# A change to a kernel

A Trainium2 kernel in raw Bass. Each change is traced through the code before it is run; then its result is given, and at the end why.

## The inputs

From the reference program:

~~~python
D_MODEL = 1024
BATCH = 1
SEQ = 512
DEPTH = 1
DEC_BATCH = 8
DEC_SEQ = 8
PAST_LEN = 2048
PAGE_SIZE = 128
HEAD_DIM = 64
D_ATTN = D_MODEL // 2
N_HEADS = D_ATTN // HEAD_DIM
N_KV_HEADS = N_HEADS // 4
GQA_GROUP = N_HEADS // N_KV_HEADS
KV_DIM = N_KV_HEADS * HEAD_DIM
N_BRANCH = 3
CMP_LEN = 32
CMP_STRIDE = 16
CMP_HIDDEN = HEAD_DIM
SEL_BLOCK = 64
N_SEL = 16
WINDOW = 512
ROT_DIM = HEAD_DIM // 4
ROPE_THETA = 500000.0
D_CONV = D_MODEL - D_ATTN
CONV_W = 3
D_MIX = D_ATTN + D_CONV
D_FF = ((8 * D_MODEL + 3 * 256 - 1) // (3 * 256)) * 256
N_IN = D_ATTN + 2 * N_BRANCH * KV_DIM + N_BRANCH * N_HEADS + 3 * D_CONV
Q_BLOCK = 64
EPS = 1e-6
NEG_INF = -1e30
SEL_BONUS = 1e3
kernel_name = 'hymba_nsa_shortconv_adaln_step'
~~~

The reference program's inputs, by name, type and shape:

~~~text
x_prompt: float32 [1, 512, 1024]
x_sample: float32 [8, 8, 1024]
cache_k_cmp: float32 [1, 160, 128, 2, 64]
cache_v_cmp: float32 [1, 160, 128, 2, 64]
cache_k_slc: float32 [1, 160, 128, 2, 64]
cache_v_slc: float32 [1, 160, 128, 2, 64]
state_k_win: float32 [1, 8, 512, 2, 64]
state_v_win: float32 [1, 8, 512, 2, 64]
state_conv: float32 [1, 8, 2, 512]
page_table: int32 [8, 16]
c_prompt: float32 [1, 1024]
c_sample: float32 [8, 1024]
w_ada: float32 [1, 1024, 6144]
b_ada: float32 [1, 6144]
ln1_g: float32 [1, 1024]
w_in: float32 [1, 1024, 2840]
q_norm_g: float32 [1, 64]
k_norm_g: float32 [1, 3, 64]
pe_cmp: float32 [1, 32, 64]
w_ck1: float32 [1, 2048, 64]
w_ck2: float32 [1, 64, 64]
w_cv1: float32 [1, 2048, 64]
w_cv2: float32 [1, 64, 64]
w_conv: float32 [1, 3, 512]
attn_out_g: float32 [1, 512]
conv_out_g: float32 [1, 512]
w_o: float32 [1, 1024, 1024]
ln2_g: float32 [1, 1024]
w_gu: float32 [1, 1024, 5632]
w_down: float32 [1, 2816, 1024]
~~~

## The kernel

This version passes the check below. Parts that the changes do not touch are left out, as marked.

~~~python
from contextlib import ExitStack
import concourse.bass as bass
import numpy as np
from concourse import mybir
ALU = mybir.AluOpType
ACT = mybir.ActivationFunctionType
AX = mybir.AxisListType.X
F32 = mybir.dt.float32
F32R = mybir.dt.float32r
I32 = mybir.dt.int32
U32 = mybir.dt.uint32
D = 1024
SEQ, NB, NQ = 512, 8, 8
TS = NB * NQ
TOK = SEQ + TS
HALF = TOK // 2
HD, NH, NKV, G = 64, 8, 2, 4
PAST = 2048
CH = PAST // 16
NC = CH - 1
PCH = SEQ // 16
PNC = PCH - 1
NF = 2816
NFT = NF // 128
# ... lines 25 to 30 left out
WR = 4
CR = 4
TM = [128, 128, 128, 128, TS]
# ... lines 34 to 37 left out
TQ, TKC, TVC, TKS, TVS, TKW, TVW, TG, TEND = 0, 512, 640, 768, 896, 1024, 1152, 1280, 1304
C_ID, C_P8, C_ROPE, C_ROPEC, C_CAUS, C_CMB, C_CM01, C_NEW, C_WIN, C_OVL, C_TRI, C_ONE, C_END = np.cumsum(
# ... lines 40 to 45 stand in the diff
NFAST = len(FAST)
# ... lines 47 to 93 left out
    for gp in range(4):
# ... lines 95 to 106 left out
def plan_banks():
    start, ring, wide, low_ring, extra = [], [], [], [], []
# ... lines 109 to 122 left out
    for n in range(3):
        for m in range(4):
            ring += [("cv", n, m, h) for h in range(2)]
            if n == 2:
# ... lines 127 to 132 left out
                if m in (2, 3):
                    ring.append(("cmp", 14 + m))
# ... lines 135 to 156 stand in the diff
        ring += [("PT", gp, i) for i in range(6)]
# ... lines 158 to 164 stand in the diff
            low_ring += [("pS", s, k) for k in range(2)]
# ... lines 166 to 179 left out
    before = len(ring)
# ... lines 181 to 189 left out
    last = [(("hT", 4, 0), 5)] + [(key, (6, 7, 2, 3, 4, 0, 1, 5)[i % 8]) for i, key in enumerate(keys)]
    last += [(("dn", n, t), b) for n, banks in enumerate(((5, 6, 7, 2, 3), (4, 0, 1, 5, 6))) for t, b in zip(DN_ORDER, banks)]
# ... lines 192 to 198 stand in the diff
            b = banks[i % len(banks)]
            at[k] = (b, used[b])
            used[b] += 1
# ... lines 202 to 210 stand in the diff
    return c
def decoder_kernel(nc, a, o):
    at = plan_banks()
    chunks = plan_weights()
    chunk_of = {k: i for i, (k, _) in enumerate(chunks)}
    with ExitStack() as ctx:
        place = {}
        def sb(name, cols, dt=F32, parts=128):
            place[name] = -(-nc.sbuf_base // 32) * 32
            return ctx.enter_context(nc.sbuf_tensor(name, [parts, cols], dt))
# ... lines 221 to 223 left out
        def sem(name):
            return ctx.enter_context(nc.semaphore(name))
        bank = [ctx.enter_context(nc.psum_tensor(f"bank{i}", [128, 512], F32)) for i in range(8)]
        bank_filled = [sem(f"bank_filled{i}") for i in range(8)]
        bank_free = [sem(f"bank_free{i}") for i in range(8)]
# ... lines 229 to 235 stand in the diff
        ppTc = hbuf[0:PNC, 1024:2048].rearrange("p (h n) -> p h n", h=8)
        proj = sb("proj", 6 * 4 * HALF)
        pj = proj[:, 0:5 * TEND].rearrange("p (t n) -> p t n", t=5)
# ... lines 239 to 243 left out
        cring = arena[:, 0:CR * 2048].rearrange("p (r n) -> p r n", r=CR)
        xin = [arena[:, c:c + D] for c in (2048, 3072, 5120, 6144, 7168)]
        xnb = arena[:, 0:2048].rearrange("p (s n) -> p s n", s=2)
        late = arena[:, CR * 2048:NFT * TOK]
        hcT = late[:, 0:4 * TOK].rearrange("p (f n) -> p f n", f=4)
        ssb, wsb = late[:, 0:2112], late[:, 2112:2688]
# ... lines 250 to 259 left out
        qblk = uvT[:, 1024:1536]
        csb, ctb, cpx = uvT[:, 1668:1668 + NC], uvT[0:NC, 1800:1928], uvT[0:NC, 1928:2056]
# ... lines 262 to 270 left out
        mem = sb("mem", 4 * TOK + 2048 + 7168)
        vTt = mem[:, 0:4 * TOK]
# ... lines 273 to 278 stand in the diff
        kcT = [att[:, c:c + 128] for c in (4096, 4224, 4352, 4480, 4608, 4736, 3712, 3840, 3968)]
        kcm = att[:, 4864:6016].rearrange("p (b n) -> p b n", b=9)
        vcm = att[:, 6016:7168].rearrange("p (b n) -> p b n", b=9)
# ... lines 282 to 287 left out
        winb = mem[:, 4 * TOK:4 * TOK + 2048]
        selb = sb("selb", 512)
        wnd = winb.rearrange("p (x b n) -> p x b n", x=2, b=2)
# ... lines 291 to 303 left out
        small = sb("small", 256)
# ... lines 305 to 311 left out
        orows = uvT[:, 0:4 * 192]
# ... lines 313 to 319 stand in the diff
        pcp = pct[:, :].rearrange("p (h n) -> p h n", h=8)
        epst = sb("epst", 1)
        ident = cst[:, C_ID:C_ID + 128]
# ... lines 323 to 357 left out
        kcP = pairs_at("kcP", proj, spare + 256, 64)[:, :].rearrange("p (y n) -> p y n", y=2)
# ... lines 359 to 380 left out
        (ident_loaded, consts_loaded, gains_loaded, c_loaded, comp_w_loaded, comp_k_loaded, bias_loaded, conv_state_loaded,
         pages_loaded, pages_spread, turned) = (
            sem(n) for n in ("ident_loaded", "consts_loaded", "gains_loaded", "c_loaded", "comp_w_loaded", "comp_k_loaded",
                             "bias_loaded", "conv_state_loaded", "pages_loaded", "pages_spread", "turned"))
# ... lines 385 to 391 stand in the diff
            sem(n) for n in ("xin_loaded", "rows_back", "rows_out", "stored", "kvc_stored"))
        x1_out, x1_first_out, x1_back, slot_high, slot_low, made, seg_sum, seg_mid, seg_last, seg_high, seg_low, first_silu, second_silu, t_made, c22_made, gu_done = (
            sem(n) for n in ("x1_out", "x1_first_out", "x1_back", "slot_high", "slot_low", "made", "seg_sum", "seg_mid", "seg_last", "seg_high", "seg_low",
                             "first_silu", "second_silu", "t_made", "c22_made", "gu_done"))
        dve_step, act_step = sem("dve_step"), sem("act_step")
        (cleared, scrow_ready, x_square, x_root, xn_ready, hT_ready, u_end_ready, y_ready, y_square, y_inv,
         vT_ready, v_scaled, half_ready, pre_ready, silu_ready, nrm_square, nrm_root, nrm_done, gate_exp, gates_ready,
# ... lines 399 to 410 stand in the diff
            b, n = at[key]
            if n:
                eng.wait_ge(bank_free[b], n)
        def want_filled(eng, key):
            b, n = at[key]
            eng.wait_ge(bank_filled[b], n + 1)
        def want_emptied(eng, key):
            b, n = at[key]
            eng.wait_ge(bank_free[b], n + 1)
        def fills(ins, key):
            ins.then_inc(bank_filled[at[key][0]], 1)
        def frees(ins, key):
            ins.then_inc(bank_free[at[key][0]], 1)
# ... lines 424 to 428 left out
        def weights(pe, key):
            i = chunk_of[key]
# ... lines 431 to 440 stand in the diff
# ... lines 441 to 444 left out
        def high(copy, dst, src):
            return copy(dst, src)
# ... lines 447 to 547 left out
        def _(sp):
# ... lines 549 to 624 left out
# ... lines 625 to 631 stand in the diff
# ... lines 632 to 646 left out
# ... lines 647 to 653 stand in the diff
# ... lines 654 to 716 left out
        def _(pool):
            want_emptied(pool, ("pages",))
            def constants_load():
                pool.dma_start(cst[:, C_ROPE:C_END], a["consts"][:, C_ROPE:C_END]).then_inc(consts_loaded, 16)
                pool.dma_start(gains[:, 0:64], a["q_norm_g"].to_broadcast([128, 64])).then_inc(consts_loaded, 16)
                for i in range(3):
# ... lines 723 to 730 stand in the diff
                                   ).then_inc(win_loaded[x], 16)
            for i, (name, b) in enumerate(caches):
                if i >= CR:
                    pool.wait_ge(turned, i - CR + 1)
                for n in range(4):
                    pool.indirect_dma_start(cring[:, slot_of(i), 512 * n:512 * n + 512], None,
                                            a[name].rearrange("l n (c i s) k d -> (l n c i) (s k d)", i=4, s=4),
                                            bass.IndirectOffsetOnAxis(idq[:, 8 * n + b:8 * n + b + 1], 0)
# ... lines 739 to 758 stand in the diff
                if gp == 0:
# ... lines 760 to 768 stand in the diff
                    at0, cols = (2 * l + y) * 32 * 512, slice(512 * y, 512 * y + 512)
                    pool.dma_start(gbc[:, 0, cols], bass.AP(g_rows.tensor, at0, [[0, 128], [1, 512]])).then_inc(gates_in, 16)
# ... lines 771 to 830 left out
        def _(act):
# ... lines 832 to 868 left out
                act.copy(half[:, :, 0:m], ps(("pre", u))[64:128, 0:2 * n].rearrange("p (k c) -> p k c", k=2)[:, :, 1:n]
                         ).then_inc(half_ready, 1)
# ... lines 871 to 956 left out
                    frees(act.copy(hcT[:, m, HALF * h:HALF * h + HALF], ps(("cv", 0, m, h))[:, 0:HALF]), ("cv", 0, m, h))
            for j in range(9, 12):
                high_job1(j)
            def turned_blocks(i):
                want_filled(act, ("kct", i))
                nb, m = (4, NC) if i < 2 else (1, PNC)
                for b in range(4 * i, 4 * i + nb):
                    c0 = 128 * (b - 4 * i)
                    ins = act.copy(kcT[b][:, 0:m], ps(("kct", i))[:, c0:c0 + m])
                frees(ins, ("kct", i))
# ... lines 967 to 969 left out
            def cmp_turned(gp):
                want_filled(act, ("cPT", gp))
                if gp:
                    want_filled(act, ("cO", gp - 1))
# ... lines 974 to 983 stand in the diff
# ... lines 984 to 986 left out
                if m == 1:
# ... lines 988 to 992 left out
                    act.activation(gat[0:TS, 96:120], pj[0:TS, 4, TG:TEND], ACT.Exp, scale=-1.0).then_inc(gate_exp, 1)
                if m == 2:
# ... lines 995 to 1007 stand in the diff
            def queries_high(t):
                want_filled(act, ("qP", t))
                high(act.copy, qP[t][:, 0], ps(("qP", t))[:, :].rearrange("p (g n) -> p g n", g=4)).then_inc(qp_high, 1)
            def prompt_keys_high():
# ... lines 1012 to 1023 stand in the diff
                frees(act.activation(yrs[:, HALF * h:HALF * h + HALF], ps(("yss", h))[:, 0:HALF], ACT.Sqrt,
# ... lines 1025 to 1040 stand in the diff
                    queries_high(0)
                act.wait_ge(s_min, 2 * gp + 1)
                for c0, c1, col in ((0, 1024, 114), (1024, 2112, 119)):
                    act.activation(ssb[:, c0:c1], ssb[:, c0:c1], ACT.Exp, bias=small[:, 112:113], scale=-1.0,
# ... lines 1045 to 1057 stand in the diff
                want_filled(act, ("pO", t))
# ... lines 1059 to 1214 left out
                frees(act.activation(dst, ps(("gp", i))[:, 0:HALF], ACT.Silu), ("gp", i))
# ... lines 1216 to 1273 left out
        def _(dve):
# ... lines 1275 to 1285 left out
            def evac(key, dst, src):
                want_filled(dve, key)
                frees(dve.tensor_copy(dst, src), key)
# ... lines 1289 to 1298 left out
            frees(dve.scalar_tensor_tensor(idx[:, :], ps(("chunks",))[:, 0:NB], 8.0, cst[:, C_P8:C_P8 + 1].to_broadcast([128, NB]),
                                           ALU.mult, ALU.add), ("chunks",))
# ... lines 1301 to 1317 left out
                frees(dve.tensor_tensor(dst, ps(("ada", g))[:, :], dst, ALU.add), ("ada", g))
# ... lines 1319 to 1356 left out
                                        ps(("pre", u))[0:64, 0:2 * n].rearrange("p (k c) -> p k c", k=2)[:, :, 0:m], ALU.add),
                      ("pre", u))
            turn_chunks(0)
            for u in range(16):
# ... lines 1361 to 1364 left out
                if u == 0:
                    evac(("cT",), cT[:, :].rearrange("p (k r) -> p k r", r=32)[:, :, 0:9],
                         ps(("cT",))[:, 0:72].rearrange("p (k r) -> p k r", r=9))
# ... lines 1368 to 1377 stand in the diff
                    x_normed(0)
# ... lines 1379 to 1436 left out
            def norm_inverse(group):
                c0, c1 = norm_cols(group)
                dve.wait_ge(nrm_root, group + 1)
                link(dve.reciprocal(hss[:, c0:c1], hrt[:, c0:c1]))
            def norm_apply(i):
                name, P, n, t0, nt, nh, gain = NORMS[i]
                v = norm_view(i)
                rs = hss[0:P, NORM_COL[i]:NORM_COL[i] + n].rearrange("p (t h) -> p t h", t=nt).unsqueeze(3).to_broadcast([P, nt, nh, 64])
                link(dve.tensor_tensor(v, v, rs, ALU.mult))
                gn = gains[0:P, 64 * gain:64 * gain + 64].unsqueeze(1).unsqueeze(1).to_broadcast([P, nt, nh, 64])
                link(dve.tensor_tensor(v, v, gn, ALU.mult))
                if name == "kcm":
                    cs = cst[0:P, C_ROPEC:C_ROPEC + 16].unsqueeze(1).to_broadcast([P, nt, 16])
                else:
                    cs = cst[0:P, C_ROPE + 16 * t0:C_ROPE + 16 * (t0 + nt)].rearrange("p (t c) -> p t c", t=nt)
                cos, sin = (cs[:, :, x:x + 8].unsqueeze(2).to_broadcast([P, nt, nh, 8]) for x in (0, 8))
                x1, x2 = v[:, :, :, 0:8], v[:, :, :, 8:16]
                r = [nrm_room[i // 11][1][0:P, 8 * n * j:8 * n * j + 8 * n].rearrange("p (t h d) -> p t h d", t=nt, h=nh) for j in range(4)]
                dve.tensor_tensor(r[0], x1, cos, ALU.mult)
                dve.tensor_tensor(r[1], x2, sin, ALU.mult)
                dve.tensor_tensor(r[2], x2, cos, ALU.mult)
                link(dve.tensor_tensor(r[3], x1, sin, ALU.mult))
                dve.tensor_tensor(x1, r[0], r[1], ALU.subtract)
                dve.tensor_tensor(x2, r[2], r[3], ALU.add).then_inc(nrm_done, 1)
                dve.wait_ge(nrm_done, i + 1)
# ... lines 1462 to 1512 left out
            def cmp_scores(gp):
                key = ("cS", gp)
                want_filled(dve, key)
                if gp:
                    want_filled(dve, ("cPT", gp - 1))
                frees(dve.tensor_tensor_reduce(csb, ps(key)[:, 0:NC], cst[:, C_CAUS:C_CAUS + NC], -QS, 3e38, ALU.add, ALU.min,
                                               small[:, 100:101]), key)
# ... lines 1520 to 1523 left out
            def cmp_groups(gp):
                want_emptied(dve, ("cPT", gp))
                link(dve.tensor_reduce(cpg, ctb.rearrange("p (a g q) -> p a q g", a=4, g=4), AX, ALU.add))
                dve.tensor_copy(cpx.rearrange("p (a g q) -> p a g q", a=4, g=4), cpg.unsqueeze(2).to_broadcast([NC, 4, 4, 8])
                                ).then_inc(c_group, 1)
            def cmp_importance(gp):
                key = ("imp", gp)
                want_filled(dve, key)
                frees(dve.tensor_scalar(imps[:, :], ps(key)[:, 1:31], LIFT, None, ALU.mult), key)
# ... lines 1533 to 1562 left out
            for m in range(4):
# ... lines 1564 to 1578 left out
                if m == 2:
# ... lines 1580 to 1585 left out
                    for z in (gat[:, 0:96], gat[0:TS, 96:120]):
# ... lines 1587 to 1593 stand in the diff
                z = yrs[:, 144 * i:144 * i + 144]
                link(dve.reciprocal(z, z))
            def scale_conv(m):
# ... lines 1597 to 1620 stand in the diff
                mb = cst[:, C_CMB + PNC * t:C_CMB + PNC * (t + 1)].unsqueeze(1).to_broadcast([128, 4, PNC])
# ... lines 1622 to 1648 left out
            def queries_low(t):
                dve.wait_ge(qp_high, t + 1)
                frees(low(dve, qP[t][:, 1], ps(("qP", t))[:, :].rearrange("p (g n) -> p g n", g=4), qP[t][:, 0]), ("qP", t))
# ... lines 1652 to 1703 stand in the diff
                    cmp_masked(0)
                    cmp_shifted()
# ... lines 1706 to 1722 stand in the diff
                link(dve.reciprocal(small[:, 116:118], small[:, 114:116]))
# ... lines 1724 to 1954 left out
                frees(dve.tensor_tensor(dst, gated, ps(("gp", i))[:, 0:HALF], ALU.mult), ("gp", i))
# ... lines 1956 to 2079 left out
        def _(pe):
            def turn(dst, src):
                P = src.shape[0]
                return pe.transpose(dst, src, ident[0:P, 0:P])
# ... lines 2084 to 2102 left out
            def ada_step(g, kk):
                key = ("ada", g)
                if kk == 0:
                    want_free(pe, key)
                w = weights(pe, ("ada", g, kk))
                for j in range(4):
                    ins = pe.matmul(ps(key)[32 * j:32 * j + 32, :], cT[:, 32 * kk:32 * kk + 32], w[:, j, :],
                                    start=kk == 0, stop=kk == 7)
                if kk == 7:
                    fills(ins, key)
                else:
                    ins.then_inc(ada_read, 1)
# ... lines 2115 to 2173 left out
            fills(turn(ps(("chunks",))[:, 0:NB], ptf), ("chunks",))
# ... lines 2175 to 2233 left out
            def turn_blocks(i):
                pe.wait_ge(nrm_done, 12 if i == 2 else 11)
                key = ("kct", i)
                want_free(pe, key)
                for b in range(4 * i, min(4 * i + 4, 9)):
                    m = NC if b < 8 else PNC
                    c0 = 128 * (b - 4 * i)
                    ins = turn(ps(key)[:, c0:c0 + m], kcm[0:m, b, :])
                fills(ins, key)
            def cmp_scores(gp):
                key = ("cS", gp)
                want_free(pe, key)
                for b in range(2):
                    bb = 2 * gp + b
                    ins = pe.matmul(ps(key)[64 * b:64 * b + 64, 0:NC], qblk[:, 64 * bb:64 * bb + 64], kcT[bb][:, 0:NC],
                                    start=True, stop=True)
                fills(ins, key)
# ... lines 2251 to 2255 left out
            def cmp_values(gp):
                key = ("imp", gp)
                want_free(pe, key)
                pe.wait_ge(c_group, gp + 1)
                fills(pe.matmul(ps(key)[:, 0:32], cpx, cst[0:NC, C_OVL:C_OVL + 32],
                                start=True, stop=True), key)
# ... lines 2262 to 2270 stand in the diff
                for m in range(4):
# ... lines 2272 to 2280 left out
                    if n == 2:
# ... lines 2282 to 2296 left out
                            compress_second(14 + m)
# ... lines 2298 to 2304 stand in the diff
            for m in range(4):
                ins = turn(ps(("ulast",))[0:18, 128 * m:128 * m + 128], ulast[:, 18 * m:18 * m + 18])
            fills(ins, ("ulast",))
            want_free(pe, ("kTn",))
# ... lines 2309 to 2336 stand in the diff
                for b in range(2):
                    bb = 2 * gp + b
# ... lines 2339 to 2354 left out
            def values(gp):
                for i in range(6):
                    want_emptied(pe, ("PT", gp, i))
                for x in range(2):
# ... lines 2359 to 2364 left out
                    if x:
                        vv = [wnd[:, 1, b, :].rearrange("p (s n) -> p s n", s=4) for b in range(2)]
                        pp, ns, vc = pTw, 4, TVW
                    else:
# ... lines 2369 to 2380 stand in the diff
            def turn_prompt_keys():
# ... lines 2382 to 2409 left out
            def prompt_scores(s):
# ... lines 2411 to 2417 left out
                for j, g in enumerate(gs):
                    side_by_side([ps(("pS", s, k))[:, w * j:w * j + w] for k in range(NKV)], t, g,
# ... lines 2420 to 2428 stand in the diff
                    last = pe.matmul(ps(key)[:, 0:HALF], cst[:, C_ONE:C_ONE + 128], hcT[:, m, HALF * h:HALF * h + HALF],
                                     start=m == 0, stop=m == 3)
# ... lines 2431 to 2466 stand in the diff
                values(gp)
# ... lines 2468 to 2692 left out
    arrays, ins, outs = {}, {}, {}
# ... lines 2694 to 2697 left out
        ins[name] = nc.dram_tensor(f"in_{name}", x.shape, _mybir.dt.from_np(x.dtype), kind="ExternalInput").ap()
# ... lines 2699 to 2703 left out
~~~

## The check

Each version is built for the chip and then run in the instruction-level simulator with its race detector on. The run must end, and the outputs must be finite and agree with the reference within bounds. A version can fail by a data race, a semaphore race, a deadlock, NaN or inf, wrong values, a read of memory that it has not written, or a refusal by the build. The simulator fills memory that was never written with NaN and refuses most reads of bytes that still belong to an earlier tile. The race detector takes semaphore waits and drains, with what follows from them, as order. Queue order serves between TensorE's matmuls and transposes, except in the row-tile case below; on another engine it does not order a compute instruction's write after an earlier compute instruction's read, whatever the distance. It also counts as data races, when nothing orders them, two engines on one PSUM bank and 32-partition quadrant, reads included; two matmuls from different row tiles of one tiling mode into one bank and quadrant; and two Pool instructions in which different Q7 cores both read or both write the same 16 partitions, the cores being counted from each operand's start partition. A wait on an engine's compute instruction covers its earlier compute instructions. Most reads of SBUF or PSUM bytes last written under another tensor's name are refused, padding included.

## Change 1, to the kernel above

~~~diff
--- before.py
+++ after.py
@@ -40,6 +40,8 @@
     [0, 128, 8, 80, 16, 512, 124, 124, 256, 512, 32, 900, 128]).tolist()
 ADA_AT = {4: 0, 5: 1, 6: 2, 7: 3, 8: 4, 9: 5, 10: 6, 11: 7}
 ADA1_AT = {2: 0, 3: 1, 5: 2, 6: 3, 8: 4, 9: 5, 11: 6, 13: 7}
+ADA2_AT = {(0, 1): 0, (0, 3): 1, (1, 1): 2, (1, 3): 3}
+ADA2_LATE = {1: (4,), 2: (5,), 3: (6, 7)}
 X_AT = {8: (0, 1), 9: (2, 3), 10: (4,)}
 FAST = [(f, m) for f in range(1, 4) for m in (1, 2)] + [(f, m) for f in range(1, 4) for m in (5, 6, 7, 4, 3)]
 FAST += [(f, m) for f in range(4, NFT) for m in (1, 2, 5, 6, 7, 4, 3)]
@@ -135,22 +137,18 @@
                 if m == 2:
                     ring.append(("cPT", 0))
                 if m == 3:
-                    ring.append(("imp", 0))
+                    ring += [("qR", i) for i in range(4)] + [("imp", 0)]
     ring += [("kct", 1), ("ulast",), ("kTn",)]
     pairs = len(ring)
-    def turned(gp, c):
-        return [("T", gp, c, b) for b in range(2)]
-    ring += turned(0, 0) + [("yss", 0)] + turned(0, 1) + [("yss", 1)]
+    def keyed(gp):
+        return [("cS", gp + 1)] * (gp < 3) + [("S", gp, i) for i in range(4)] + [("W", gp, i) for i in range(4)]
+    ring += [("yss", 0), ("yss", 1)] + keyed(0)
     wide += [("cO", 0)]
     for gp in range(4):
         more = gp < 3
-        ring += [("S", gp, 0)] + turned(gp, 2) + [("S", gp, 1)]
-        ring += [("cS", gp + 1)] * more
-        ring += turned(gp, 3) + [("S", gp, 2)] + turned(gp, 4) + [("kct", 2)] * (gp == 0) + [("S", gp, 3), ("Sn", gp)]
-        ring += [("cPT", gp + 1)] * more
-        ring += [("S", gp, 4)]
+        ring.append(("Sn", gp))
         if more:
-            ring.append(("imp", gp + 1))
+            ring += [("cPT", gp + 1), ("imp", gp + 1)]
             wide.append(("cO", gp + 1))
         else:
             ring += [("kP", x) for x in range(2)] + [("qP", 0)] + [("pcS", 0, k) for k in range(2)]
@@ -158,7 +156,7 @@
         if not more:
             ring += [("pS", 0, k) for k in range(2)] + [("qP", 1)] + [("pS", 1, k) for k in range(2)]
         if more:
-            ring += turned(gp + 1, 0) + turned(gp + 1, 1)
+            ring += [("kct", 2)] * (gp == 0) + keyed(gp + 1)
         wide += [("O", gp, 0), ("O", gp, 1)]
     for s in range(2, NST + LAG + 1):
         if s < NST:
@@ -192,7 +190,7 @@
     at, used = {}, [0] * 8
     for keys, banks in ((start, (0, 1, 2, 3, 4, 5, 7)), ([("ada", 0)], (6,)), ([("cmp", 15)], (7,)),
                         ([("in", n, t) for n in range(3) for t in range(5)], range(8)),
-                        (ring[:pairs], (0, 1, 2, 3, 4, 5)), (ring[pairs:before], (0, 1, 2, 3, 4)),
+                        (ring[:pairs], (0, 1, 2, 3, 4, 7)), (ring[pairs:before], (0, 1, 2, 3, 4)),
                         (low_ring, (0, 1, 2, 3, 4)), (extra, (5,)),
                         (ring[before:], (0, 1, 2, 3, 4, 5)), (wide, (6, 7))) + tuple(([k], (b,)) for k, b in last):
         for i, k in enumerate(keys):
@@ -202,9 +200,13 @@
     return at
 def plan_weights():
     c = [(("ada", 0, kk), None) for kk in range(8)]
-    c += [((kind, n, kh), None) for kind in ("in", "cv") for n in range(3) for kh in range(2)]
+    c += [(("in", n, kh), None) for n in range(3) for kh in range(2)]
+    for n in range(3):
+        c += [(("cv", n, kh), None) for kh in range(2)]
+        c += [(("ada", 2, kk), None) for kk in ADA2_AT.values() if kk // 2 == n]
     c += [(("pc", x, 0), None) for x in range(2)]
-    c += [(("ada", g, kk), None) for g in (2, 1) for kk in range(8)]
+    c += [(("ada", 2, kk), None) for kk in range(len(ADA2_AT), 8)]
+    c += [(("ada", 1, kk), None) for kk in range(8)]
     c += [(("wo", n, kh), ("wo", max(n, kh), 4)) for n in range(2) for kh in range(2)]
     c += [(("gu", f, 0), None) for f in range(NFT)]
     c += [(("dn", n, kc), None) for n in range(2) for kc in DN_KC[n]]
@@ -229,7 +231,6 @@
         cst = sb("cst", C_END)
         hbuf = sb("hbuf", 8 * TOK)
         hT = hbuf[:, :].rearrange("p (k n) -> p k n", k=8)
-        kTc = hbuf[:, 0:2048].rearrange("p (b s n) -> p b s n", b=2, s=2)
         pT = hbuf[:, 2048:4096].rearrange("p (s n) -> p s n", s=16)
         pTn = hbuf[0:TS, 4096:4352].rearrange("p (x n) -> p x n", x=2)
         ppT = [hbuf[:, c:c + 512].rearrange("p (k n) -> p k n", k=4) for c in (0, 512, 3072, 3584)]
@@ -273,6 +274,9 @@
         vT = vTt.rearrange("p (f n) -> p f n", f=4)
         att = mem[:, 4 * TOK + 2048:]
         w1v = att[:, 0:2048].rearrange("p (x j r h) -> p x j r h", x=2, j=8, r=2)
+        kT = [z.rearrange("p (s k e n) -> p k e s n", s=16, k=2, e=2) for z in (att[:, 0:2048], hbuf[:, 0:2048])]
+        kTw = late[:, 3200:4224].rearrange("p (b s k e n) -> p b k e s n", b=2, s=4, k=2, e=2)
+        qR = [list(pieces) for pieces in ((att[:, 2948:3204], att[:, 3204:3460]), (hbuf[:, 4352:4608], late[:, 4224:4480]))]
         gbc = att[:, 5120:7168].rearrange("p (s n) -> p s n", s=2)
         rk1, yrs = att[:, 2048:2948], att[:, 4864:5440]
         kTn = att[:, 3584:3712].rearrange("p (x n) -> p x n", x=2)
@@ -313,7 +317,6 @@
         orow = orows[:, :].rearrange("p (g c n) -> p g c n", g=4, c=3)
         pti = sb("pti", 16, I32, parts=NB)[:, :]
         idx = sb("idx", 8, U32)
-        idh = sb("idh", 16, U32)
         idq = sb("idq", 32, U32)
         pebt = sb("pebt", 2, parts=64)
         pct = sb("pct", 8 * PNC)
@@ -385,7 +388,6 @@
         x_loaded = [sem(f"x_loaded{t}") for t in range(5)]
         w_loaded = [sem(f"w_loaded{i}") for i in range(WR)]
         cache_loaded = [sem(f"cache_loaded{i}") for i in range(CR)]
-        cache_rest_loaded = [sem(f"cache_rest_loaded{i}") for i in range(CR)]
         win_loaded = [sem(f"win_loaded{i}") for i in range(2)]
         gates_out, gates_in, gates_back = sem("gates_out"), sem("gates_in"), sem("gates_back")
         xin_loaded, rows_back, rows_out, stored, kvc_stored = (
@@ -399,12 +401,12 @@
          c_exp, c_prob, c_group, sel_ready, s_min, s_exp, o_row, p_in, p_exp, p_prob, p_soft, attn_ready, a_square, x1_inv, last_mod,
          a_root, a_ready, o_ready, p_recip, p_scaled, x1_ready, x1_square, x1_root, x1n_ready, dn_read, out_ready, hi_ready, lo_ready,
          wo_tail, wo_high, wo_low, c_high, c_low, o_high, o_low, conv_read, h_low, h_high, h_low2, hi1_ready, lo1_ready, in_read, h1_sample, h1_mod,
-         h1_hi, halves_ready, first_high, first_low, ada_read, kp_high, kp_low, qp_high, in_tail_ready, dn_tail_ready) = (sem(n) for n in (
+         h1_hi, keys_turned, q_placed, first_high, first_low, ada_read, kp_high, kp_low, qp_high, in_tail_ready, dn_tail_ready) = (sem(n) for n in (
             "cleared scrow_ready x_square x_root xn_ready hT_ready u_end_ready y_ready y_square y_inv "
             "vT_ready v_scaled half_ready pre_ready silu_ready nrm_square nrm_root nrm_done gate_exp gates_ready "
             "c_exp c_prob c_group sel_ready s_min s_exp o_row p_in p_exp p_prob p_soft attn_ready a_square x1_inv last_mod "
             "a_root a_ready o_ready p_recip p_scaled x1_ready x1_square x1_root x1n_ready dn_read out_ready hi_ready lo_ready wo_tail wo_high wo_low c_high c_low o_high o_low conv_read h_low h_high h_low2 hi1_ready lo1_ready in_read h1_sample h1_mod "
-            "h1_hi halves_ready first_high first_low ada_read kp_high kp_low qp_high in_tail_ready dn_tail_ready").split())
+            "h1_hi keys_turned q_placed first_high first_low ada_read kp_high kp_low qp_high in_tail_ready dn_tail_ready").split())
         def ps(key):
             return bank[at[key][0]]
         def want_free(eng, key):
@@ -431,10 +433,8 @@
             pe.wait_ge(w_loaded[i % WR], sum(loads_of(j) for j in range(i % WR, i + 1, WR)))
             return wch[:, i % WR]
         caches = [(("cache_k_cmp", "cache_v_cmp")[u % 2], u // 2) for u in range(16)]
-        def cache(eng, i, rest=True):
+        def cache(eng, i):
             eng.wait_ge(cache_loaded[slot_of(i)], 64 * (i // CR + 1) if i < 16 else 256 + 16 * (i // CR - 3))
-            if i >= 16 and rest:
-                eng.wait_ge(cache_rest_loaded[slot_of(i)], 16 * (i // CR - 3))
             return cring[:, slot_of(i), :].rearrange("p (s n) -> p s n", s=16)
         def slot_of(i):
             return (i + 2) % CR
@@ -625,7 +625,8 @@
             for i in range(WR):
                 load(i)
             bias(0)
-            for i in range(WR, done):
+            upto = chunk_of["cv", 1, 1] + 1
+            for i in range(WR, upto):
                 load(i)
             count = 0
             def store(dst, src):
@@ -647,7 +648,7 @@
             for b in range(NB):
                 count += store(o["s_v_win"][0, b, SEQ - NQ:SEQ].rearrange("q k d -> q (k d)"),
                                pj[NQ * b:NQ * b + NQ, 4, TVW:TVW + 128])
-            for i in range(done, done + 2):
+            for i in range(upto, done + 2):
                 load(i)
             want_filled(sp, ("sconv",))
             for piece in range(1, 4):
@@ -723,8 +724,10 @@
                     pool.dma_start(gains[:, 64 + 64 * i:128 + 64 * i], a["k_norm_g"][0, i:i + 1, :].to_broadcast([128, 64])
                                    ).then_inc(consts_loaded, 16)
             def window(gp, x):
-                if gp:
-                    want_filled(pool, (("T", gp - 1, 4, 1), ("O", gp - 1, 1))[x])
+                if gp and x:
+                    want_filled(pool, ("O", gp - 1, 1))
+                elif gp:
+                    pool.wait_ge(keys_turned, 3 * gp)
                 for b in range(2):
                     pool.dma_start(wnd[:, x, b, :],
                                    a[f"state_{'kv'[x]}_win"][0, 2 * gp + b].rearrange("(c s) k d -> c (s k d)", s=4)
@@ -739,20 +742,19 @@
                                             ).then_inc(cache_loaded[slot_of(i)], 16)
                 if i == 15:
                     constants_load()
-            def page(i, name, b, h):
-                pool.indirect_dma_start(cring[:, slot_of(i), 1024 * h:1024 * h + 1024], None,
-                                        a[name].rearrange("l n (c h s) k d -> (l n c h) (s k d)", h=2, s=8),
-                                        bass.IndirectOffsetOnAxis(idh[:, 8 * h + b:8 * h + b + 1], 0)
-                                        ).then_inc((cache_loaded, cache_rest_loaded)[h][slot_of(i)], 16)
-            pool.wait_ge(halves_ready, 1)
+            def page(i, name, b):
+                pool.indirect_dma_start(cring[:, slot_of(i), :], None,
+                                        a[name].rearrange("l n (c s) k d -> (l n c) (s k d)", s=16),
+                                        bass.IndirectOffsetOnAxis(idx[:, b:b + 1], 0)
+                                        ).then_inc(cache_loaded[slot_of(i)], 16)
+            want_emptied(pool, ("chunks",))
             pool.wait_ge(turned, 14)
             want_filled(pool, ("cv", 2, 1, 1))
             for gp in range(4):
-                for h in range(2):
-                    for b in range(2):
-                        if gp:
-                            want_filled(pool, ("T", gp - 1, 2 * h + 1, b))
-                        page(16 + 4 * gp + b, "cache_k_slc", 2 * gp + b, h)
+                for b in range(2):
+                    if gp:
+                        pool.wait_ge(keys_turned, 3 * (gp - 1) + b + 1)
+                    page(16 + 4 * gp + b, "cache_k_slc", 2 * gp + b)
                 if gp == 0:
                     want_filled(pool, ("cv", 2, 3, 1))
                 window(gp, 0)
@@ -760,9 +762,8 @@
                     pool.wait_ge(turned, 16)
                 else:
                     want_filled(pool, ("O", gp - 1, 0))
-                for h in range(2):
-                    for b in range(2):
-                        page(18 + 4 * gp + b, "cache_v_slc", 2 * gp + b, h)
+                for b in range(2):
+                    page(18 + 4 * gp + b, "cache_v_slc", 2 * gp + b)
                 window(gp, 1)
             def gates_load(l):
                 for y in range(2):
@@ -974,10 +975,7 @@
                 frees(act.copy(ctb, ps(("cPT", gp))[0:NC, 0:128]), ("cPT", gp))
             def cmp_rows(gp):
                 want_filled(act, ("cO", gp))
-                for i in range(4):
-                    r = slice(32 * i, 32 * i + 32)
-                    ins = act.copy(orow[r, gp, 0, :], ps(("cO", gp))[r, 64 * (i % 2):64 * (i % 2) + 64])
-                frees(ins, ("cO", gp))
+                frees(act.copy(orow[:, gp, 0, :], ps(("cO", gp))[:, 0:64]), ("cO", gp))
             for m in range(4):
                 act.wait_ge(y_ready, m + 1)
                 act.activation(hcT[:, m, :], vT[:, m, :], ACT.Square).then_inc(y_square, 1)
@@ -995,13 +993,6 @@
                     second_chunks(17)
                     hidden(17)
                     cmp_turned(0)
-            def key_part(gp, c):
-                want_filled(act, ("T", gp, c, 0))
-                if c >= 2:
-                    want_filled(act, ("S", gp, c - 2))
-                elif gp:
-                    want_filled(act, ("S", gp - 1, c + 3))
-                frees(act.copy(kTc[:, 0, c % 2, :], ps(("T", gp, c, 0))[:, :]), ("T", gp, c, 0))
             def cmp_prob(t):
                 act.wait_ge(p_in, t + 1)
                 act.activation(pct[:, :], pct[:, :], ACT.Exp, scale=QS).then_inc(p_exp, 1)
@@ -1012,12 +1003,14 @@
                 for x in range(2):
                     want_filled(act, ("kP", x))
                     high(act.copy, kP[0][:, x], ps(("kP", x))[:, :]).then_inc(kp_high, 1)
+            for i in range(4):
+                want_filled(act, ("qR", i))
+                frees(act.copy(qR[i // 2][i % 2], ps(("qR", i))[:, 0:256]), ("qR", i))
             cmp_rows(0)
             turned_blocks(1)
             want_filled(act, ("ulast",))
             frees(act.copy(ulr, ps(("ulast",))[0:18, :]), ("ulast",))
             for h in range(2):
-                key_part(0, h)
                 if h == 0:
                     nrm(2)
                 want_filled(act, ("yss", h))
@@ -1025,16 +1018,8 @@
                                      bias=epst[:, 0:1], scale=1.0 / 512), ("yss", h))
             for gp in range(4):
                 more = gp < 3
-                key_part(gp, 2)
                 if more:
                     cmp_exp(gp + 1)
-                key_part(gp, 3)
-                key_part(gp, 4)
-                if gp == 0:
-                    turned_blocks(2)
-                    want_emptied(act, ("kct", 2))
-                    high(act.copy, kcP[:, 0, 0:PNC], kcT[8][:, 0:PNC]).then_inc(kp_high, 1)
-                if more:
                     cmp_turned(gp + 1)
                 else:
                     prompt_keys_high()
@@ -1045,13 +1030,18 @@
                                    accum_out=small[:, col:col + 1]).then_inc(s_exp, 1)
                 act.wait_ge(s_min, 2 * gp + 2)
                 act.activation(wsb, wsb, ACT.Exp, bias=small[:, 113:114], scale=-1.0, accum_out=small[:, 115:116]).then_inc(s_exp, 1)
-                for i in (0, 2, 4):
+                for i in range(6):
                     want_filled(act, ("PT", gp, i))
+                    if i == 5:
+                        frees(act.copy(pTn, ps(("PT", gp, i))[0:TS, 0:256].rearrange("p (x n) -> p x n", x=2)), ("PT", gp, i))
+                        break
                     dst = pTw if i == 4 else pT[:, 4 * i:4 * i + 4, :]
                     frees(act.copy(dst, ps(("PT", gp, i))[:, :].rearrange("p (s n) -> p s n", s=4)), ("PT", gp, i))
+                if gp == 0:
+                    turned_blocks(2)
+                    want_emptied(act, ("kct", 2))
+                    high(act.copy, kcP[:, 0, 0:PNC], kcT[8][:, 0:PNC]).then_inc(kp_high, 1)
                 if more:
-                    key_part(gp + 1, 0)
-                    key_part(gp + 1, 1)
                     cmp_rows(gp + 1)
             cmp_prob(0)
             def out_square(t):
@@ -1368,10 +1358,6 @@
                     evac(("rows",), colT[:, :], ps(("rows",))[:, 0:52])
                     for x in range(2):
                         evac(("peb", x), pebt[:, x:x + 1], ps(("peb", x))[64 * x:64 * x + 64, 0:1])
-                if u == 1:
-                    want_emptied(dve, ("chunks",))
-                    dve.tensor_scalar(idh[:, 0:8], idx[:, :], 2.0, None, ALU.mult)
-                    dve.tensor_scalar(idh[:, 8:16], idx[:, :], 2.0, 1.0, ALU.mult, ALU.add).then_inc(halves_ready, 1)
                 if u == 7:
                     dve.wait_ge(x_root, 1)
                     link(dve.reciprocal(small[:, 16:21], small[:, 8:13]))
@@ -1587,7 +1573,6 @@
                         link(dve.tensor_scalar(z, z, 1.0, None, ALU.add))
                         link(dve.reciprocal(z, z))
             cmp_evac(17)
-            cmp_importance(0)
             def invert_conv(i):
                 want_emptied(dve, ("yss", 0))
                 want_emptied(dve, ("yss", 1))
@@ -1597,24 +1582,32 @@
                 dve.scalar_tensor_tensor(vT[:, m, :], vT[:, m, :], colT[:, 20 + m:21 + m], yrs, ALU.mult, ALU.mult
                                          ).then_inc(vT_ready, 1)
             evac(("kTn",), kTn, ps(("kTn",))[:, 0:128].rearrange("p (x n) -> p x n", x=2))
-            def key_part(gp, c):
-                if c >= 2:
-                    want_filled(dve, ("S", gp, c - 2))
-                elif gp:
-                    want_filled(dve, ("S", gp - 1, c + 3))
-                evac(("T", gp, c, 1), kTc[:, 1, c % 2, :], ps(("T", gp, c, 1))[:, :])
+            def turn_keys(gp):
+                if gp:
+                    want_filled(dve, ("S", gp - 1, 3))
+                else:
+                    want_filled(dve, ("cv", 2, 3, 1))
+                    want_filled(dve, ("pre", 17))
+                for b, dst in enumerate((att[:, 0:2048], hbuf[:, 0:2048])):
+                    cache(dve, 16 + 4 * gp + b)
+                    dve.transpose(dst, cring[:, slot_of(16 + 4 * gp + b), :]).then_inc(keys_turned, 1)
+                if gp:
+                    want_filled(dve, ("W", gp - 1, 3))
+                dve.wait_ge(win_loaded[0], 32 * (gp + 1))
+                dve.transpose(late[:, 3200:4224], winb[:, 0:1024]).then_inc(keys_turned, 1)
             def masked(key, dst, src, mask, col):
                 want_filled(dve, key)
                 return dve.tensor_tensor_reduce(dst, src, mask, -QS, 3e38, ALU.add, ALU.min, small[:, 104 + col:105 + col])
-            def scores(gp, c):
-                key = ("S", gp, c)
-                if c < 4:
-                    m = selb[:, 128 * gp:128 * gp + 128].unsqueeze(1).to_broadcast([128, 4, 128])
-                    ins = masked(key, ssb[:, 512 * c:512 * c + 512].rearrange("p (s n) -> p s n", s=4),
-                                 ps(key)[:, :].rearrange("p (s n) -> p s n", s=4), m, c)
-                else:
-                    ins = masked(key, wsb[:, 0:512], ps(key)[:, :], cst[:, C_WIN:C_WIN + 512], 5)
-                frees(ins, key)
+            def scores(gp, i):
+                key = ("S", gp, i)
+                m = selb[:, 128 * gp + 32 * i:128 * gp + 32 * i + 32].unsqueeze(1).to_broadcast([128, 16, 32])
+                frees(masked(key, ssb[:, 0:2048].rearrange("p (s i n) -> p i s n", i=4, n=32)[:, i],
+                             ps(key)[:, :].rearrange("p (s n) -> p s n", s=16), m, i), key)
+            def window_scores(gp, i):
+                key = ("W", gp, i)
+                m = cst[:, C_WIN:C_WIN + 512].rearrange("p (s i n) -> p i s n", i=4, n=32)[:, i]
+                frees(masked(key, wsb[:, 0:512].rearrange("p (s i n) -> p i s n", i=4, n=32)[:, i],
+                             ps(key)[:, 0:128].rearrange("p (s n) -> p s n", s=4), m, 16 + i), key)
             def cmp_masked(t):
                 if t:
                     want_filled(dve, ("pcPT", t - 1, 1))
@@ -1652,52 +1645,44 @@
             def sample_heads(gp, x):
                 key = ("O", gp, x)
                 want_filled(dve, key)
-                for i in range(4):
-                    r = slice(32 * i, 32 * i + 32)
-                    ins = dve.tensor_scalar(orow[r, gp, 1 + x, :], ps(key)[r, 64 * (i % 2):64 * (i % 2) + 64],
-                                            small[r, 116 + x:117 + x], None, ALU.mult)
-                frees(ins, key)
+                frees(dve.tensor_scalar(orow[:, gp, 1 + x, :], ps(key)[:, 0:64], small[:, 116 + x:117 + x], None, ALU.mult), key)
             def heads_done(gp):
                 want_emptied(dve, ("cO", gp))
                 want_emptied(dve, ("O", gp, 1))
                 dve.tensor_copy(small[:, 251:252], orow[:, gp, 2, 0:1]).then_inc(o_row, 1)
-            key_part(0, 0)
+            turn_keys(0)
+            cmp_importance(0)
             cmp_rank(0)
             cmp_select(0)
-            key_part(0, 1)
             for gp in range(4):
                 more = gp < 3
                 if gp:
                     want_filled(dve, ("PT", gp - 1, 5))
-                scores(gp, 0)
-                key_part(gp, 2)
-                scores(gp, 1)
-                if gp == 0:
-                    norm_inverse(2)
-                    norm_apply(11)
                 if more:
                     cmp_scores(gp + 1)
-                key_part(gp, 3)
-                if gp:
-                    sample_heads(gp - 1, 0)
+                scores(gp, 0)
+                scores(gp, 1)
                 if more:
                     cmp_probs(gp + 1)
                 scores(gp, 2)
-                key_part(gp, 4)
-                if gp:
-                    sample_heads(gp - 1, 1)
-                if more:
-                    cmp_groups(gp + 1)
-                if gp:
-                    heads_done(gp - 1)
                 scores(gp, 3)
                 nm = cst[:, C_NEW + 64 * gp:C_NEW + 64 * gp + 64]
                 link(masked(("Sn", gp), ssb[:, 2048:2112], ps(("Sn", gp))[:, 0:64], nm, 4))
                 dve.tensor_reduce(small[:, 112:113], small[:, 104:109], AX, ALU.min).then_inc(s_min, 1)
-                frees(masked(("Sn", gp), wsb[:, 512:576], ps(("Sn", gp))[:, 64:128], nm, 6), ("Sn", gp))
-                scores(gp, 4)
-                want_emptied(dve, ("S", gp, 4))
-                dve.tensor_reduce(small[:, 113:114], small[:, 109:111], AX, ALU.min).then_inc(s_min, 1)
+                if gp:
+                    sample_heads(gp - 1, 0)
+                    sample_heads(gp - 1, 1)
+                    heads_done(gp - 1)
+                for i in range(4):
+                    window_scores(gp, i)
+                frees(masked(("Sn", gp), wsb[:, 512:576], ps(("Sn", gp))[:, 64:128], nm, 20), ("Sn", gp))
+                want_emptied(dve, ("Sn", gp))
+                dve.tensor_reduce(small[:, 113:114], small[:, 120:125], AX, ALU.min).then_inc(s_min, 1)
+                if more:
+                    cmp_groups(gp + 1)
+                if gp == 0:
+                    norm_inverse(2)
+                    norm_apply(11)
                 if not more:
                     keys_low()
                     queries_low(0)
@@ -1706,17 +1691,9 @@
                     dve.wait_ge(bias_loaded, 64)
                     ada_rows(2)
                 if more:
+                    turn_keys(gp + 1)
                     cmp_importance(gp + 1)
                     cmp_rank(gp + 1)
-                for i in (1, 3, 5):
-                    key = ("PT", gp, i)
-                    if i == 5:
-                        evac(key, pTn, ps(key)[0:TS, 0:256].rearrange("p (x n) -> p x n", x=2))
-                    else:
-                        evac(key, pT[:, 4 * i:4 * i + 4, :], ps(key)[:, :].rearrange("p (s n) -> p s n", s=4))
-                if more:
-                    key_part(gp + 1, 0)
-                    key_part(gp + 1, 1)
                     cmp_select(gp + 1)
                 dve.wait_ge(s_exp, 3 * gp + 3)
                 link(dve.tensor_tensor(small[:, 114:115], small[:, 114:115], small[:, 119:120], ALU.add))
@@ -2262,9 +2239,9 @@
                 key = ("cO", gp)
                 want_free(pe, key)
                 want_emptied(pe, ("cPT", gp))
-                for b in range(2):
-                    ins = pe.matmul(ps(key)[64 * b:64 * b + 64, 0:128], ctb[:, 64 * b:64 * b + 64], vcm[0:NC, 2 * gp + b, :],
-                                    start=True, stop=True)
+                for j in range(4):
+                    ins = pe.matmul(ps(key)[32 * j:32 * j + 32, 0:64], ctb[:, 32 * j:32 * j + 32],
+                                    vcm[0:NC, 2 * gp + j // 2, 64 * (j % 2):64 * (j % 2) + 64], start=True, stop=True)
                 fills(ins, key)
             pe.wait_ge(consts_loaded, 80)
             for n in range(3):
@@ -2298,7 +2275,18 @@
                         if m == 2:
                             cmp_turn(0)
                         if m == 3:
+                            for i in range(4):
+                                want_free(pe, ("qR", i))
+                            for i in range(4):
+                                key, r = ("qR", i), slice(32 * i, 32 * i + 32)
+                                for j in range(4):
+                                    ins = pe.matmul(ps(key)[32 * j:32 * j + 32, 0:256].rearrange("p (b n) -> p b n", b=NB),
+                                                    ident[r, r], qblk[r].rearrange("p (b k n) -> p k b n", b=NB, k=NKV)[:, i // 2],
+                                                    start=True, stop=True)
+                                fills(ins, key)
                             cmp_values(0)
+                    if (n, m) in ADA2_AT:
+                        ada_step(2, ADA2_AT[n, m])
             turn_blocks(1)
             pe.wait_ge(u_end_ready, 4)
             want_free(pe, ("ulast",))
@@ -2309,28 +2297,26 @@
             for x, c in enumerate((TKS, TKW)):
                 ins = turn(ps(("kTn",))[:, 64 * x:64 * x + 64], pj[0:TS, 4, c:c + 128])
             fills(ins, ("kTn",))
-            def turn_keys(gp, c):
-                for b in range(2):
-                    key = ("T", gp, c, b)
-                    want_free(pe, key)
-                    if c < 4:
-                        kk = cache(pe, 16 + 4 * gp + b, c >= 2)[:, 4 * c:4 * c + 4, :]
-                    else:
-                        pe.wait_ge(win_loaded[0], 32 * (gp + 1))
-                        kk = wnd[:, 0, b, :].rearrange("p (s n) -> p s n", s=4)
+            def score(gp, name, kk, n):
+                for i in range(4):
+                    want_free(pe, (name, gp, i))
+                last = [None] * 4
+                for x in range(2):
                     for i in range(4):
-                        ins = turn(ps(key)[:, 128 * i:128 * i + 128], kk[:, i, :])
-                    fills(ins, key)
-            def score(gp, c):
-                key = ("S", gp, c)
-                want_free(pe, key)
-                for b in range(2):
-                    want_emptied(pe, ("T", gp, c, b))
-                for b in range(2):
-                    bb = 2 * gp + b
-                    ins = pe.matmul(ps(key)[64 * b:64 * b + 64, :], qblk[:, 64 * bb:64 * bb + 64], kTc[:, b, c % 2, :],
-                                    start=True, stop=True)
-                fills(ins, key)
+                        r = slice(32 * i, 32 * i + 32)
+                        for j in range(4):
+                            c = slice(32 * (2 * gp + j // 2), 32 * (2 * gp + j // 2) + 32)
+                            last[i] = pe.matmul(ps((name, gp, i))[32 * j:32 * j + 32, 0:n], qR[j % 2][x][r, c],
+                                                kk[j // 2][r, j % 2, x], start=x == 0, stop=x == 1)
+                for i in range(4):
+                    fills(last[i], (name, gp, i))
+            def scores(gp):
+                if gp < 3:
+                    cmp_scores(gp + 1)
+                pe.wait_ge(keys_turned, 3 * gp + 2)
+                score(gp, "S", kT, 512)
+                pe.wait_ge(keys_turned, 3 * gp + 3)
+                score(gp, "W", [kTw[:, b] for b in range(2)], 128)
             def score_new(gp):
                 key = ("Sn", gp)
                 want_free(pe, key)
@@ -2369,12 +2355,12 @@
                         vv = [cache(pe, 18 + 4 * gp + b) for b in range(2)]
                         pp, ns, vc = pT, 16, TVS
                     for s in range(ns):
-                        for b in range(2):
-                            r = slice(64 * b, 64 * b + 64)
-                            pe.matmul(ps(key)[r, 0:128], pp[:, s, r], vv[b][:, s, :], start=s == 0, stop=False)
-                    for b in range(2):
-                        r = slice(64 * b, 64 * b + 64)
-                        ins = pe.matmul(ps(key)[r, 0:128], pTn[:, x, r], pj[0:TS, 4, vc:vc + 128], start=False, stop=True)
+                        for j in range(4):
+                            r, c = slice(32 * j, 32 * j + 32), slice(64 * (j % 2), 64 * (j % 2) + 64)
+                            pe.matmul(ps(key)[r, 0:64], pp[:, s, r], vv[j // 2][:, s, c], start=s == 0, stop=False)
+                    for j in range(4):
+                        r, c0 = slice(32 * j, 32 * j + 32), vc + 64 * (j % 2)
+                        ins = pe.matmul(ps(key)[r, 0:64], pTn[:, x, r], pj[0:TS, 4, c0:c0 + 64], start=False, stop=True)
                     fills(ins, key)
             def rows(h):
                 return slice(64 * (h // G), 64 * (h // G) + 64)
@@ -2420,9 +2406,8 @@
                                  [kP[y][:, br, 0:w] for y in range(2)])
                 for k in range(NKV):
                     fills(ins[k], ("pS", s, k))
+            pe.wait_ge(y_square, 4)
             for h in range(2):
-                turn_keys(0, h)
-                pe.wait_ge(y_square, 4)
                 key = ("yss", h)
                 want_free(pe, key)
                 for m in range(4):
@@ -2431,36 +2416,27 @@
                 fills(last, key)
             want_emptied(pe, ("kct", 1))
             want_emptied(pe, ("kTn",))
+            for i in range(4):
+                want_emptied(pe, ("qR", i))
+            scores(0)
             for gp in range(4):
                 more = gp < 3
-                score(gp, 0)
-                turn_keys(gp, 2)
-                score(gp, 1)
-                if more:
-                    cmp_scores(gp + 1)
-                turn_keys(gp, 3)
-                score(gp, 2)
-                turn_keys(gp, 4)
-                if gp == 0:
-                    turn_blocks(2)
-                score(gp, 3)
                 score_new(gp)
                 if more:
                     cmp_turn(gp + 1)
-                score(gp, 4)
-                if not more:
+                    cmp_values(gp + 1)
+                else:
                     turn_prompt_keys()
                     turn_prompt_queries(0)
-                ada_step(2, 2 * gp)
-                if more:
-                    cmp_values(gp + 1)
-                ada_step(2, 2 * gp + 1)
+                for kk in ADA2_LATE.get(gp, ()):
+                    ada_step(2, kk)
                 if not more:
                     prompt_cmp_products(0)
                 turn_probs(gp)
                 if more:
-                    turn_keys(gp + 1, 0)
-                    turn_keys(gp + 1, 1)
+                    if gp == 0:
+                        turn_blocks(2)
+                    scores(gp + 1)
                 else:
                     prompt_scores(0)
                     turn_prompt_queries(1)
~~~

### Trace

1. Hunks in order.
 - Tables: ADA2_AT and ADA2_LATE.
 - `plan_banks`: four `qR` keys; `keyed(gp)` (cS, S×4, W×4) replaces `T`; `kct 2` moves; the pairs ring swaps bank 5 for 7.
 - `plan_weights`: ada 2 chunks 0-3 go between cv chunks.
 - Buffers: `kTc` and `idh` leave; `kT` (att, hbuf), `kTw` and `qR` enter. Semaphores `halves_ready` and `cache_rest_loaded` become `keys_turned` and `q_placed`.
 - sp: loads split at `upto`.
 - Pool: whole-row pages, new waits.
 - ACT: cmp_rows in one copy, qR copies, all PT copies.
 - DVE: `turn_keys` by block transposes, new score layout, reordering.
 - PE: column-tiled cO and O, qR products, row-tiled scores, reordering.

2. Banks against PE order. Ring after `kTn`: yss0, yss1, cS1, S0..3, W0..3, Sn0, cPT1, imp1, PT×6, kct2, cS2, S... PE issues yss, `scores(0)` (cS1, S, W), `score_new`, `cmp_turn(1)`, `cmp_values(1)`, `turn_probs(0)`, `turn_blocks(2)`, `scores(1)`. These agree. At gp=3: Sn, kP, qP0, pcS, PT, pS, matched by the PE calls. In the pairs phase: cv(2,3,h), cmp 17, qR×4, imp 0, kct1, ulast, kTn, also matched. Four consecutive keys on a 5- or 6-bank ring take four different banks.

3. Bank 7 joins the pairs ring; bank 6 does not. `wide` alternates 6, 7: cO0 6, cO1 7, O00 6, O01 7, cO2 6. Bank 7's earlier uses are counted first, and cO1 comes after them on PE. Ada 2 now opens as early as cv(0,1) and stays open; bank 5 is no longer in the pairs ring, so no other `start` clears it, provided that `extra` begins with ada 2 (its lines are left out).

4. Weights. After `in`, the chunks are cv0 (2), ada 0, ada 1, cv1 (2), ada 2, ada 3, cv2 (2), pc (2), ada 4-7. PE consumes ada 0 after (0,1), ada 1 after (0,3), 2 after (1,1), 3 after (1,3), 4 at gp=1, 5 at gp=2, 6 and 7 at gp=3. With WR=4, cv1's first chunk replaces cv0's first, released before (0,3): no cycle. `upto` = 8+6+2+2+2 = 20. Whether the stores that follow wait on something that needs cv2 is in left-out lines, as is `done`; nothing printed makes a cycle.

5. Does the block transpose give the layout the scores read? `dve.transpose(dst, cring[...])` on 32×32 blocks places src[32i+c, 32w+a] at [32i+a, 32w+c]. The Trainium skill's Vector engine page says the DVE transposes independent 32×32 blocks, which is what is wanted here. Column 32w is (s, k, e), so `p (s k e n)` with s=16, k=2, e=2 gives n=32: 2048 columns. Partition 32i+a holds feature 32e+a for chunk 32i+n. The window has b·4·2·2·32 = 1024, equal to `winb[:, 0:1024]`.

6. Does qR match? For i=2k+x, `ident[r, r]` copies rows 32i of qblk into each quadrant j; `[:, i // 2]` takes head k of [8, 2, 32], 256 columns. `qR[j % 2][x][r, c]`, with c = 32·(2gp+j//2), has K=32 at the same partitions r as the keys. x=0 starts and x=1 stops, so all 64 features are summed. DVE then writes `(s i n)` position 128s+32i+n with mask columns 128gp+32i: the old column order.

7. Row tiles. Could two row tiles meet in one bank and quadrant? In `score`, row tile i writes only bank `(name, gp, i)`; j selects the quadrant. The PSUM page says a `first_mm` clears only the quadrants written, so interleaved groups are independent. S to W reuse goes through `want_free`. The qR products follow the same pattern. No conflict.

8. The score output is `[32, 512]` while the moving operand is [32, 16, 32]; the qR product rearranges its output, this one does not. Counts are equal (512, and 128 for W), in one bank. Whether the builder wants equal ranks is not shown; the Trainium skill does not say. This remains a small risk.

9. Column tiling. cO: `ctb[:, 32j:32j+32]` with vcm columns 64·(j%2) lands at rows 32j, columns 0:64; the old copy picked rows 32i at columns 64·(i%2). Same values. O is the same, with the final `pTn` term at K=64 from row 0, and `sample_heads` reads 0:64.

10. Overwrites by `turn_keys`. gp=0 waits `("cv", 2, 3, 1)` (hT read) and `("pre", 17)` (w1v read). gp=1 waits S(0,3), whose last matmul is the last of S, before overwriting kT; W(0,3) before kTw. hbuf 4352:4608 was hT; qR is issued after cv(2,3,*) and ACT waits for qR filled, so that closes. att 2948:3460 lies between rk1's end 2948 and kTn's 3584. late is 12672−8192 = 4480 columns, so 4224:4480 ends exactly. Other users of late 3200+ or of that att gap are in left-out lines.

11. Pages. `cache` for i=16 needs 256+16 on slot (18)%4=2; one page adds 16. `turned` 14 frees slots 2 and 3, 16 frees slots 0 and 1. Page 20 waits keys_turned 1, page 21 waits 2, window(1,0) waits 3; a middle trip, gp=2: 4, 5, 6; last, gp=3: 7, 8, 9. DVE makes exactly three increments per gp. `idx` is written by the op that frees `chunks`, and Pool waits that. Row 16·128 = 2048 elements equals the slot.

12. Deadlock at gp=0. DVE `turn_keys(0)` needs pages 16 and 17 and window 0, gated by turned 14, earlier on DVE, and cv(2,3,1), earlier on PE. imp 0 is freed only after it, but nothing there needs imp 0's bank. PE W3 needs S2's bank, p3 to p8 on the ring; DVE `scores(2)` follows `cmp_probs(1)`, which needs ACT `cmp_exp(1)`, reached after yss. Sn reuses S3's bank, freed in time. cPT1 reuses W0's bank, freed before `cmp_groups`. ACT's `turned_blocks(2)` needs kct2, issued on PE after PT, with nrm_done 12 from `norm_apply(11)` ahead of `turn_keys(1)`. `scores(1)` needs the k pages and window(1,0), not the v pages; the v pages wait O(0,0), which follows. No cycle. The last trip has no `turn_keys(4)`.

13. Same-engine order on DVE. The minima move to small 104:109 and 120:125; col 16+i gives 120..123 and 20 gives 124. The second reduce waits Sn emptied, which covers the earlier W writes. Rewrites at gp+1 follow the s_exp wait, itself after s_min. Scores of gp start after PT(gp−1,5) filled, so ssb and wsb are free. cpx is rewritten after cPT(gp+1) emptied, behind cO(gp). sample_heads(gp−1) reads 116:118 linked at the end of the previous trip. Whether anything else owns 120:125 is not visible.

14. ACT now does all PT copies, freeing each; PE `values` waits all six emptied. pT of gp is rewritten after PT(gp) filled, hence after values(gp−1). `q_placed` is unused and harmless.

15. Weighing: no printed line leads to a failure. The riskiest access is the row-tiled `score`, closed by one bank per i in `ps((name, gp, i))`, and the transpose into hbuf, closed by `want_filled(dve, ("cv", 2, 3, 1))`. Residual risk is in unseen owners of late 3200:4480 and small 120:125, and in the builder's view of operand ranks. The forecast is a pass.

Verdict before the run: it passes the check (chance of passing: 69 in 100).

### Result

The version passed the check. It also gave the right result on a Trainium2 chip.

## Why change 1 passed

A near version deadlocked:

~~~text
DeadlockException: Deadlock detected!
simulate(): machine quiescent with 17 timeline(s) still parked — deadlock:
  core 0 I-1626: parked on SemWait { wait: SyncWait { sync_type: semaphore, id: 102, ant_name: Some("bank_filled2"), wait_mode: sem_ge_imm, wait_value: Some(19), wait_reg: None }, receive_overhead_ns: 4 }
  core 0 I-258: parked on SemWait { wait: SyncWait { sync_type: semaphore, id: 237, ant_name: Some("ada_read"), wait_mode: sem_ge_imm, wait_value: Some(12), wait_reg: None }, receive_overhead_ns: 0 }
[cut]
~~~

From that version to this one:

~~~diff
--- before.py
+++ after.py
@@ -1674,6 +1674,4 @@
                     sample_heads(gp - 1, 1)
                     heads_done(gp - 1)
-                if more:
-                    cmp_groups(gp + 1)
                 for i in range(4):
                     window_scores(gp, i)
@@ -1681,4 +1679,6 @@
                 want_emptied(dve, ("Sn", gp))
                 dve.tensor_reduce(small[:, 113:114], small[:, 120:125], AX, ALU.min).then_inc(s_min, 1)
+                if more:
+                    cmp_groups(gp + 1)
                 if gp == 0:
                     norm_inverse(2)
~~~

The place that could most easily have broken is where DVE calls `cmp_groups(gp + 1)`. After the pairs phase the ring deals its keys over `(0, 1, 2, 3, 4)`. From `("yss", 0)` on, cS1 takes bank 2, S2 bank 0, S3 bank 1, W0 bank 2, W3 bank 0, Sn0 bank 1 and cPT1 bank 2. So PE cannot issue `cmp_turn(1)` until DVE has freed W0.

`cmp_groups` opens with `want_emptied(dve, ("cPT", gp))`. ACT meets that only after `want_filled(act, ("cPT", gp))`.

The near version called `cmp_groups` ahead of `window_scores(gp, i)`. DVE waited for cPT1 to be emptied, ACT for it to be filled, and PE for W0, which only DVE's later instruction frees. The message's wait on `bank_filled2` is likely ACT's wait for cPT1. The wait for `ada_read` 12 fits too: ada 0 gives 7 and the four early ada 2 steps give 4, so 11 is reached and the twelfth comes at gp=1.

The passing order puts `frees(masked(key, wsb[...` in `window_scores` before `cmp_groups(gp + 1)`. The rule comes from the code: a bank's next fill waits for its last free, and DVE runs its instructions in order. The message confirms the deadlock.

The trace in hindsight. The forecast was right. Step 12 decided it: "cPT1 reuses W0's bank, freed before `cmp_groups`" is exactly the order that the near version lacked. Step 15 named other accesses as riskiest and did not single this one out.

Step 1 is false in one place: "`halves_ready` and `cache_rest_loaded` become `keys_turned` and `q_placed`". Only `halves_ready` is replaced by those two names; the `cache_rest_loaded` list is dropped. Step 13 is loose where it says that the minima move to small 104:109: that range was already in use, and only the window minima move, from 109:111 to 120:125.

The pass settles step 8's doubt about the `[32, 512]` output against a [32, 16, 32] moving operand. The simulator and chip runs also showed no harm from the unseen users of `late` and `small` that steps 10 and 13 left open. Steps 3 and 4 rested on left-out lines for `extra`, `done` and the stores.

To carry over. When a change re-deals a ring of PSUM banks and reorders work on the consumer, work out which earlier key each new key's bank held, and check that the engine frees that key before it waits on anything downstream of the new one.
